# A change to a kernel

A Trainium2 kernel in Tile. Each change is traced through the code before it is run; then its result is given, and at the end why.

## The inputs

From the reference program:

~~~python
D_MODEL = 1024
BATCH = 1
SEQ = 512
DEPTH = 1
EPS = 1e-6
NEG_INF = -1e30
FORCE_SCORE = 1e4
N_BRANCH = 3
GMLP_WIDTH = 1024
GMLP_GROUPS = 4
GMLP_GROUP_DIM = GMLP_WIDTH // GMLP_GROUPS
GMLP_CHUNK = 128
NSA_HEADS = 16
NSA_KV_GROUPS = 4
NSA_HEAD_DIM = 64
NSA_HPG = NSA_HEADS // NSA_KV_GROUPS
NSA_Q_WIDTH = NSA_HEADS * NSA_HEAD_DIM
NSA_KV_WIDTH = NSA_KV_GROUPS * NSA_HEAD_DIM
CMP_BLOCK = 32
CMP_STRIDE = 16
CMP_HIDDEN = 256
SEL_BLOCK = 64
SEL_TOP_N = 16
WINDOW = 512
NSA_Q_CHUNK = 64
RNN_WIDTH = 1024
RNN_HEADS = 16
RNN_HEAD_DIM = RNN_WIDTH // RNN_HEADS
CONV_WIDTH = 4
LRU_C = 8.0
D_FF = -(-8 * D_MODEL // (3 * 256)) * 256
IN_SPLITS = (GMLP_WIDTH, GMLP_WIDTH, NSA_Q_WIDTH, 6 * NSA_KV_WIDTH, N_BRANCH * NSA_HEADS, RNN_WIDTH, RNN_WIDTH, N_BRANCH * D_MODEL)
D_IN = sum(IN_SPLITS)
kernel_name = "hybrid_gmlp_nsa_rglru_block"
~~~

The reference program's inputs, by name, type and shape:

~~~text
x: float32 [1, 512, 1024]
g_pre_mix: float32 [1, 1024]
g_post_mix: float32 [1, 1024]
g_pre_ffn: float32 [1, 1024]
g_post_ffn: float32 [1, 1024]
w_in: float32 [1, 1024, 9776]
gmlp_ln_g: float32 [1, 1024]
gmlp_ln_b: float32 [1, 1024]
gmlp_ws: float32 [1, 4, 128, 128]
gmlp_bs: float32 [1, 4, 128]
nsa_pe_k: float32 [1, 32, 64]
nsa_pe_v: float32 [1, 32, 64]
nsa_wk1: float32 [1, 2048, 256]
nsa_wk2: float32 [1, 256, 64]
nsa_wv1: float32 [1, 2048, 256]
nsa_wv2: float32 [1, 256, 64]
rnn_conv_w: float32 [1, 4, 1024]
rnn_conv_b: float32 [1, 1024]
rnn_wa: float32 [1, 16, 64, 64]
rnn_ba: float32 [1, 1024]
rnn_wx: float32 [1, 16, 64, 64]
rnn_bx: float32 [1, 1024]
rnn_lam: float32 [1, 1024]
w_br_a: float32 [1, 1024, 1024]
w_br_b: float32 [1, 1024, 1024]
w_br_c: float32 [1, 1024, 1024]
w_o: float32 [1, 1024, 1024]
w_ffn_in: float32 [1, 1024, 5632]
w_ffn_out: float32 [1, 2816, 1024]
~~~

## The kernel

This version passes the check below. Parts that the changes do not touch are left out, as marked.

~~~python
from contextlib import ExitStack, nullcontext
import concourse.bass as bass
import concourse.tile as tile
from concourse import mybir
from concourse._compat import with_exitstack
import concourse._compat as _compat
def _quiet(msg, *args, **kwargs):
    pass
_compat.warn_once_per_call_stack = _quiet
_compat.log.warn_once_per_call_stack = _quiet
try:
    import concourse.bass as _b
    _b.log.warn_once_per_call_stack = _quiet
except Exception:
    pass
F32 = mybir.dt.float32
F32R = mybir.dt.float32r
I32 = mybir.dt.int32
AF = mybir.ActivationFunctionType
OP = mybir.AluOpType
PSUM = bass.MemoryType.PSUM
S = 512
D = 1024
NK = 8
G = 4
NCMP = 31
NFF = 22
EPS = 1e-6
GELU_K = 0.044715
GELU_C = 0.7978845608028654
V_PRE, V_POST, V_PREF, V_POSTF, V_LNG, V_LNB = 0, 8, 16, 24, 32, 40
V_CW, V_CB, V_BA, V_BX, V_LAM = 48, 80, 88, 96, 104
NVEC = 112
T_XR, T_U, T_CMP, T_QKV, T_MG = 0, 16, 24, 28, 40
OUT_SHAPE = (S, D)
@with_exitstack
def hybrid_block(ctx: ExitStack, tc: tile.TileContext, A, out):
    nc = tc.nc
    V, SC, GP, PE, SY = nc.vector, nc.scalar, nc.gpsimd, nc.tensor, nc.sync
    const = ctx.enter_context(tc.tile_pool(name="const", bufs=1))
    mid = ctx.enter_context(tc.tile_pool(name="mid", bufs=1))
    stage = ctx.enter_context(tc.tile_pool(name="stage", bufs=2))
    merge = ctx.enter_context(tc.tile_pool(name="merge", bufs=1))
    wts = ctx.enter_context(tc.tile_pool(name="wts", bufs=2))
    big = ctx.enter_context(tc.tile_pool(name="big", bufs=1))
    early = tc.tile_pool(name="early", bufs=1)
    shared = early.__enter__()
    phase = [None]
    TAGS = {"h": 4, "y": 4, "m": 2}
    PHASES = ({"slab": 3, "wab": 2, "vt": 2, "xc": 1}, {"q": 2, "k": 1, "v": 1, "P": 2, "yb": 2, "mask": 1}, {"mo": 4, "x": 2, "gb": 1, "f": 1, "w2": 1})
    BANKS = [{"mm": 6, "tr": 2}, {"mm": 3, "sc": 2, "tr": 2, "o": 1}, {"mm": 6, "tr": 2}]
    psum = [None, None, None]
    def next_banks(i):
        if psum[0]:
            psum[0].__exit__(None, None, None)
        psum[0] = tc.tile_pool(name=f"psum{i}", bufs=1, space=PSUM, reuse_waits="tile")
        psum[1:] = psum[0].__enter__(), BANKS[i]
    def next_phase(i):
        if phase[0]:
            phase[0].__exit__(None, None, None)
        if i == 2:
            early.__exit__(None, None, None)
        phase[0] = tc.tile_pool(name=f"phase{i}", bufs=1, reuse_waits="tile")
        pool = phase[0].__enter__()
        for t in PHASES[i]:
            phase_pool[t] = (pool, PHASES[i][t])
    phase_pool = {}
    cnt = [0]
    def nm(s):
        cnt[0] += 1
        return f"{s}_{cnt[0]}"
    def slab(name, dt=F32, tag="slab", shape=(4, S)):
        pool, bufs = (merge if tag == "m" else big, TAGS[tag]) if tag in TAGS else phase_pool[tag]
        return pool.tile([128, *shape], dt, tag=tag, name=nm(name), bufs=bufs)
    def row(name, dt=F32, tag="row"):
        return mid.tile([128, S], dt, tag=tag, name=nm(name), bufs={"row": 6, "q32": 2, "tg": 2}[tag])
    def bank(tag):
        return psum[1].tile([128, S], F32, tag=tag, name=nm(tag), bufs=psum[2][tag])
    class Pair:
        def __init__(self, name, dt=F32, tag="slab"):
            self.t = [slab(name, dt, tag) for _ in range(2)]
        def __getitem__(self, k):
            return self.t[k // 4][:, k % 4, :]
    def f32(ap):
        return ap.bitcast(F32)
    def split(src, hi, lo, lo_eng=None):
        res["hi"] = SC.activation(hi, src, AF.Copy)
        e = lo_eng or V
        if e is GP:
            GP.tensor_sub(lo, src, f32(hi))
        else:
            res["lo"] = V.tensor_sub(lo, src, f32(hi))
    res = {}
    wlist = []
    def w_in(*tiles):
        wlist.extend((A["w_in"][t], None) for t in tiles)
    wlist += [(A["w_v"][i], None) for i in range(8)]
    w_in(T_CMP, *range(T_XR, T_XR + 8, 2))
    wlist.append((A["w_gate"], "gate"))
    w_in(*range(T_XR + 1, T_XR + 8, 2), T_CMP + 1, *range(T_XR + 8, T_XR + 16, 2), *range(T_XR + 9, T_XR + 16, 2),
         T_CMP + 2, T_CMP + 3)
    w_in(T_MG + 16, T_MG + 17)
    for j in range(8):
        wlist.append((A["w_br"][2, j], None))
        if j < 6:
            w_in(T_MG + 18 + j)
    w_in(*range(T_U, T_U + 8), *range(T_QKV, T_QKV + 3))
    wlist += [(A["w_vp"][0, i], None) for i in range(2)]
    FILL = (3, 2, 3, 8)
    fill = []
    for j in range(8):
        fill += [(A["w_in"][T_MG + j], None), (A["w_br"][0, j], None)]
    for g in range(G):
        wlist += fill[:FILL[g]]
        fill = fill[FILL[g]:]
        if g < G - 1:
            w_in(*range(T_QKV + 3 * g + 3, T_QKV + 3 * g + 6))
        if g == 1:
            wlist += [(A["w_vp"][1, i], None) for i in range(2)]
    w_in(T_MG + 8, T_MG + 9)
    for j in range(8):
        wlist.append((A["w_br"][1, j], None))
        if j < 6:
            w_in(T_MG + 10 + j)
    wlist += [(A["w_o"][k], t) for k, t in enumerate(["h"] * 4 + ["f"] + ["m"] * 2 + [None])]
    HEAD, LASTV = 2, 2
    wlist += [(A["w_fi"][i], "h" if i < 4 else None) for i in range(2 * HEAD)]
    W0 = len(wlist) - 2 * HEAD
    wlimit = [len(wlist)]
    NQ, NP = 4, NFF // 2
    NS = 2 * NQ
    fo = {}
    for n in (1, 2, 5, 6, 3, 7, 4):
        if n == 4:
            wlist += [(A["w_fo"][NP + i], None) for i in range(NS, NP)]
        wlist += [((n, q), None) for q in range(NQ)]
    wlist += [(A["w_fo"][i], None) for i in range(NS, NP)]
    wready = {}
    wnext = [0]
    wfirst = []
    def wload(upto):
        while wnext[0] < min(upto, wlimit[0]):
            i = wnext[0]
            ap, tag = wlist[i]
            if isinstance(ap, tuple):
                hi = wts.tile([128, 1024], F32R, tag="hi", name=nm("hi"), bufs=3)
                lo = wts.tile([128, 1024], F32R, tag="lo", name=nm("lo"), bufs=3)
                fo["prep"](*ap, hi, lo)
                wready[i] = (hi, lo)
                wnext[0] += 1
                continue
            raw = stage.tile([128, 1024], F32, tag="raw", name=nm("raw"), bufs=2)
            parts = [slice(0, 512), slice(512, 1024)] if i == 0 else [slice(0, 1024)]
            for n, p in enumerate(parts):
                (SC if i == n == 0 else SY).dma_start(raw[:, p], ap[:, p])
                if i == 0:
                    x_in(n + 1)
            if tag == "gate":
                hi = lo = wts.tile([128, 1024], F32R, tag="hi", name=nm("hi"), bufs=3)
                SC.activation(hi, raw, AF.Copy)
                r, h = (t.rearrange("p (k m) -> p k m", m=128)[:, :, 64:] for t in (raw, hi))
                V.tensor_sub(h, r, f32(h))
                wready[i] = (hi, lo)
                wnext[0] += 1
                continue
            if tag:
                u = slab("u", F32R, tag, (2, 1024))
                hi, lo = u[:, 0], u[:, 1]
            else:
                hi = wts.tile([128, 1024], F32R, tag="hi", name=nm("hi"), bufs=3)
                lo = wts.tile([128, 1024], F32R, tag="lo", name=nm("lo"), bufs=3)
            todo = [(raw[:, p], hi[:, p], lo[:, p], V) for p in parts]
            if i == 0:
                wfirst.extend(todo)
            else:
                split(*todo[0])
            wready[i] = (hi, lo)
            wnext[0] += 1
    wcur = [0]
    def unit():
        i = wcur[0]
        wcur[0] += 1
        wload(i + 3)
        return wready.pop(i)
    def passes(ps, hi, lo, xh, xl, m=128, n0=0, n1=S):
        t = 0
        for k in range(NK):
            for w, x in ((hi, xh), (hi, xl), (lo, xh)):
                res["mm"] = PE.matmul(ps[:m, n0:n1], w[:, k * 128:k * 128 + m], x[k][:, n0:n1], start=(t == 0),
                          stop=(t == 3 * NK - 1))
                t += 1
                if t % 6 == 0 and t < 3 * NK:
                    yield
    def matrix(ps, xh, xl, m=128):
        hi, lo = unit()
        yield from passes(ps, hi, lo, xh, xl, m)
    next_phase(0)
    next_banks(0)
    def const0(shape, name):
        return phase_pool["slab"][0].tile(shape, F32, name=name, bufs=1)
    xt = Pair("xt", tag="m")
    def x_in(k):
        SY.dma_start(xt[k], A["xT"][:, k, :])
    x_in(0)
    vec = const0([128, NVEC], "vec")
    SY.dma_start(vec, A["vec"])
    wload(1)
    ones = const0([128, 128], "ones")
    V.memset(ones, 1.0)
    warm = const.tile([128, 1], F32, name="warm")
    V.memset(warm, 0.0)
    SC.activation(warm, warm, AF.Exp)
    ident = const.tile([128, 128], F32, name="ident")
    GP.memset(ident, 0.0)
    GP.affine_select(ident, ident, pattern=[[-1, 128]], compare_op=OP.not_equal, fill=1.0,
                     base=0, channel_multiplier=1)
    cmask = shared.tile([128, 4, 32], F32, name="cmask")
    GP.memset(cmask, 0.0)
    GP.affine_select(cmask, cmask, pattern=[[128, 4], [-16, 32]], compare_op=OP.is_ge,
                     fill=-1e30, base=-31, channel_multiplier=1)
    V.memset(cmask[:, :, 31:32], -1e30)
    seen = const.tile([128, 1], F32, name="seen")
    GP.memset(seen, 1.0)
    GP.affine_select(seen, seen, pattern=[[0, 1]], compare_op=OP.is_ge, fill=0.0, base=-31,
                     channel_multiplier=1)
    def rsqrt(dst, src, n, scale, eps):
        a = const.tile([128, 8], F32, tag="rs_a", name=nm("rs_a"), bufs=2)[:, :n]
        ib = const.tile([128, 8], I32, tag="rs_i", name=nm("rs_i"), bufs=2)[:, :n]
        t = const.tile([128, 8], F32, tag="rs_t", name=nm("rs_t"), bufs=2)[:, :n]
        V.tensor_scalar(a, src, scale, eps, op0=OP.mult, op1=OP.add)
        V.tensor_scalar(ib, a.bitcast(I32), 1, None, op0=OP.logical_shift_right)
        V.tensor_scalar(dst.bitcast(I32), ib, -1.0, float(0x5F3759DF), op0=OP.mult, op1=OP.add)
        for _ in range(3):
            V.tensor_mul(t, dst, dst)
            V.scalar_tensor_tensor(t, t, -0.5, a, op0=OP.mult, op1=OP.mult)
            V.scalar_tensor_tensor(dst, t, 1.5, dst, op0=OP.add, op1=OP.mult)
    def rsqrt2(dst, src, n, under=None):
        a = const.tile([128, 8], F32, tag="rs_a", name=nm("rs_a"), bufs=2)[:, :n]
        t = const.tile([128, 8], F32, tag="rs_t", name=nm("rs_t"), bufs=2)
# ... lines 240 to 250 left out
    def spread(ps, col):
        for c in range(4):
            PE.matmul(ps[:, c * 128:(c + 1) * 128], col[:, c:c + 1].to_broadcast([128, 128]), ident,
                      start=True, stop=True)
# ... lines 255 to 259 left out
    def scaled(k):
        g = vec[:, V_PRE + k:V_PRE + k + 1]
        SC.activation(gh[k], xt[k], AF.Copy, scale=g)
        V.scalar_tensor_tensor(gl[k], xt[k], g, f32(gh[k]), op0=OP.mult, op1=OP.subtract)
    x_in(3)
    for k in range(2):
        scaled(k)
        split(*wfirst.pop(0))
    wload(2)
    for k in range(4, NK):
# ... lines 270 to 272 left out
    wload(3)
    xr = [slab("xrow", shape=(2, D)) for _ in range(2)]
    SY.dma_start(xr[0], A["x"][:, 0:2, :])
    wload(4)
    SY.dma_start(xr[1], A["x"][:, 2:4, :])
    for k in range(4, NK):
        scaled(k)
    ssx = const.tile([128, 4], F32, name="ssx")
    rstd = const.tile([128, 4], F32, name="rstd")
    rmul = const.tile([128, 3, 4], F32, name="rmul")
    rbs = row("rbs")
    half = const0([128, 3, 8], "half")
    def norm():
# ... lines 286 to 303 left out
        for k in range(NK):
            t = row("h32")
            V.scalar_tensor_tensor(t, xt[k], vec[:, V_PRE + k:V_PRE + k + 1], rbs, op0=OP.mult, op1=OP.mult)
            split(t, hh[k], hl[k])
            yield
        V.tensor_scalar(half[:, 0], vec[:, V_BX:V_BX + 8], 0.5, None, op0=OP.mult)
# ... lines 310 to 337 left out
    def gelu2(x, dst, c=None):
        s = row("gs")
        SC.activation(s, x, AF.Square, scale=GELU_K ** 0.5 if c is None else rmul[:, 0, c:c + 1])
        V.scalar_tensor_tensor(s, s, 1.0, x, op0=OP.add, op1=OP.mult)
        SC.activation(s, s, AF.Tanh, scale=GELU_C if c is None else rmul[:, 1, c:c + 1])
        V.scalar_tensor_tensor(dst, s, 1.0, x, op0=OP.add, op1=OP.mult)
    wab = {}
    def load_wab():
        raw = slab("wabr", shape=(2, NK, 128))
        SY.dma_start(raw, A["wab"])
        hi = slab("wabh", F32R, "wab", (2, NK, 128))
        lo = slab("wabl", F32R, "wab", (2, NK, 128))
        wab["hi"], wab["lo"] = hi, lo
        for _ in range(4):
            yield
        for k in range(0, NK, 2):
            split(raw[:, :, k:k + 2], hi[:, :, k:k + 2], lo[:, :, k:k + 2])
            yield
    yc = {}
# ... lines 357 to 364 left out
        def cw(w):
            return vec[:, V_CW + 8 * w + k:V_CW + 8 * w + k + 1]
# ... lines 367 to 404 left out
    def rg_tile(b, c):
        ps = bank("mm")
        yield from matrix(ps, hh, hl)
        gelu2(ps, rec[b]["GG"][:, c, :])
        rec[b]["gelu"] = c + 1
    def rec_out(b):
        yc["h", b], yc["l", b] = slab("ych", F32R, "y"), slab("ycl", F32R, "y")
        for c in range(4):
            while rec[b].get("gelu", 0) <= c:
                yield
            y = row("yc32")
            V.tensor_mul(y, rec[b]["TI"][:, c, :], rec[b]["GG"][:, c, :])
            split(y, yc["h", b][:, c, :], yc["l", b][:, c, :])
            yield
# ... lines 419 to 424 left out
        GP.affine_select(wsT, wsT, pattern=[[0, G], [1, 128]], compare_op=OP.is_ge, fill=0.0,
                         base=0, channel_multiplier=-1)
# ... lines 427 to 437 left out
        def product(c, i, kk, t, hi, lo):
            k = 2 * i + kk
            x, w = ((gh, hi), (gl, hi), (gh, lo))[t]
            res["mm"] = PE.matmul(b[c], x[k][:, c * 128:(c + 1) * 128], w[:, kk * 512:kk * 512 + 512],
                                  start=(k == 0 and t == 0), stop=(k == NK - 1 and t == 2))
# ... lines 443 to 464 left out
    def v_norm():
        st = const0([128, 4, 2, 6], "bnst")
        ag = const.tile([128, 4, 2], F32, name="bnag")
        sd = const.tile([128, 2, 4], F32, name="bnsd")
# ... lines 469 to 483 left out
    def u_tile(j):
# ... lines 485 to 496 left out
        cb = shared.tile([128, 1, 128], F32, tag="cb", name=nm("cb"), bufs=2)
# ... lines 498 to 507 left out
    gates = shared.tile([128, 4, 64], F32, name="gates")
    kcb = shared.tile([128, G, 64], F32, name="kcb")
    vch = shared.tile([128, S], F32R, name="vch")
    vcl = shared.tile([128, S], F32R, name="vcl")
# ... lines 512 to 532 left out
    def cmp_tile(i):
# ... lines 534 to 537 left out
        X = comp[kv]
# ... lines 539 to 551 left out
    def compress(kv):
# ... lines 553 to 555 left out
        w2 = const0([128, 2, 64], nm("cw2"))
# ... lines 557 to 559 left out
        X = [slab("x1", shape=(G, 8, 32)), comp[kv]]
# ... lines 561 to 580 left out
        V.scalar_tensor_tensor(t, t, 1.0, pv, op0=OP.add, op1=OP.mult)
        SC.activation(t, t, AF.Tanh, scale=GELU_C)
        V.scalar_tensor_tensor(h, t, 1.0, pv, op0=OP.add, op1=OP.mult)
# ... lines 584 to 611 left out
    at = {}
    done = set()
    yb = {}
    def q_tile(g, p):
        if p == 0:
            at[g] = dict(q=slab("q", F32R, "q"), q32=[None, None])
        Q = at[g]["q"]
# ... lines 619 to 629 left out
    def k_tile(g):
        K = slab("K", F32R, "k", (2, 2, S))
        at[g]["k"] = K
        ps = bank("mm")
        yield from matrix(ps, hh, hl)
        for br in range(2):
            src = ps[64 * br:64 * br + 64]
            for h in range(2):
                SC.activation(K[64 * h:64 * h + 64, 0, br, :], src, AF.Copy)
            for h in range(2):
                V.tensor_sub(K[64 * h:64 * h + 64, 1, br, :], src, f32(K[64 * br:64 * br + 64, 0, br, :]))
        yield
    def v_pair(n):
        us = [unit() for _ in range(2)]
        bs = [bank("mm") for _ in range(2)]
        for c in range(4):
# ... lines 646 to 654 left out
            if c == 1:
                while n == 1 and 1 not in done:
                    yield
                VV = slab("V", F32R, "v", (4, 2, 2, 2, 64))
# ... lines 659 to 665 left out
    def cmp_attn(g):
# ... lines 667 to 674 left out
        P = row("pc").rearrange("p (a h n) -> p a h n", a=4, h=4)
        P3 = P.rearrange("p a h n -> p (a h) n")
        st = mid.tile([128, 2, 4, 4], F32, tag="pcst", name=nm("pcst"), bufs=2)
# ... lines 678 to 681 left out
        V.tensor_reduce(s0, P3, axis=mybir.AxisListType.X, op=OP.max)
# ... lines 683 to 686 left out
        V.tensor_reduce(s0, P3, axis=mybir.AxisListType.X, op=OP.add)
# ... lines 688 to 694 left out
        PT = [row("pct", F32R) for _ in range(2)]
# ... lines 696 to 707 left out
    class Unit:
        po = {}
        def __init__(self, g, a, brs):
            self.g, self.a, self.brs, self.n = g, a, brs, 128 * (a + 1)
            self.blocks = [(br, kt) for br in brs for kt in range(a + 1)]
            self.pt = {}
        def part(self, j, br):
            o = self.brs.index(br) * self.n
            return self.T[:, j, o:o + self.n]
        def scores(self, j):
            g, a, n, brs = self.g, self.a, self.n, self.brs
            w = len(brs)
            if j == 0:
                self.T = slab("P", tag="P")
                self.st = mid.tile([128, 3, 4, w], F32, tag="ast", name=nm("ast"), bufs=3)
# ... lines 723 to 746 left out
        def turn(self, br, kt):
            pt = bank("tr")
            for j in range(4):
                PE.transpose(pt[:, j * 128:(j + 1) * 128], self.part(j, br)[:, kt * 128:(kt + 1) * 128], ident)
            ph, pl = row("ph", F32R), row("pl", F32R)
            split(pt, ph, pl)
            self.pt[br, kt] = ph, pl
        def values(self, br, kt):
# ... lines 755 to 759 left out
            for t, x in enumerate((ph, pl)):
                PE.matmul(po, VV[:, kt, g % 2, br].rearrange("p i d -> p (i d)"), x,
                          start=(br == 0 and kt == 0 and t == 0), stop=(br == 1 and kt == a and t == 1))
            if br == 1 and kt == a:
                o = Unit.po.pop((g, a)).rearrange("p (c r q) -> p c r q", c=2, r=2)
                for r in range(2):
# ... lines 766 to 769 left out
    def mask_in():
        mask[0] = slab("mask", tag="mask", shape=(S,))
        GP.memset(mask[0], 0.0)
        GP.affine_select(mask[0][:, 384:], mask[0][:, 384:], pattern=[[-1, 128]], compare_op=OP.is_ge,
                         fill=-1e30, base=0, channel_multiplier=1)
    def attention(fills):
        slot = [0]
        LAG_T, LAG_V, LAG_C, LAG_K = 3, 3, 4, 3
        def steps(g, slots):
            units = [Unit(g, 0, (0, 1)), Unit(g, 1, (0, 1))] + [Unit(g, a, (br,)) for a in range(2, 4) for br in range(2)]
            SQ = [(n, j) for n in range(len(units)) for j in range(4)]
            TQ = [(n, b) for n, u in enumerate(units) for b in u.blocks]
            VQ = list(TQ)
# ... lines 783 to 786 left out
            while SQ or TQ or VQ:
# ... lines 788 to 791 left out
                while room > 0:
                    if VQ and tslot.get(VQ[0], 1e9) + LAG_V <= t and g in cmp_done:
                        n, b = VQ.pop(0)
                        units[n].values(*b)
                        c = 0.43
                    elif TQ and sdone.get(TQ[0][0], 1e9) + LAG_T <= t and len(TQ) + 3 > len(VQ):
                        n, b = TQ.pop(0)
                        units[n].turn(*b)
# ... lines 800 to 802 left out
                        c = 0.41
                    elif SQ and ns < 2 and (SQ[0][0] < 2 or SQ[0][0] - 2 in tdone):
                        n, j = SQ.pop(0)
                        ns += 1
# ... lines 807 to 818 left out
        def cmp_step():
            wait[0] += 1
            if wait[0] % LAG_C == 0:
                next(nxt[0], None)
        def compressed(g):
            yield from cmp_attn(g)
            cmp_done.add(g)
        for g, fill in enumerate(fills):
# ... lines 827 to 830 left out
            for kind, gen in fill:
                while kind == "k" and more:
                    more = next(body, False)
                    slot[0] += 1
                    cmp_step()
                for _ in gen:
                    slot[0] += 1
                    age += 1
                    cmp_step()
                    if age > LAG_K and next(body, None) is None:
                        more = False
                        done.add(g)
# ... lines 843 to 851 left out
    def yb_split(tile, k0, k1):
        if k0 == 0:
            yb["h"], yb["l"] = Pair("ybh", F32R, "y"), Pair("ybl", F32R, "y")
        ks = list(range(k0, k1))
        for w in tile:
            if ks:
                k = ks.pop(0)
                split(yb["y"][k], yb["h"][k], yb["l"][k])
            yield w
        for k in ks:
            split(yb["y"][k], yb["h"][k], yb["l"][k])
    mg = {}
    def gate_part(b, j):
        ps = bank("mm")
        yield from matrix(ps, hh, hl)
        t = row("tg", tag="tg")
        mg[b, j] = t
        res["tanh"] = SC.activation(t, ps, AF.Tanh, scale=0.5)
    def branch_part(b, j, y):
        ps = bank("mm")
        yield from matrix(ps, y["h"], y["l"])
        if "m" not in mg:
            mg["m"] = Pair("merged", tag="m")
        t = mg.pop((b, j))
# ... lines 876 to 878 left out
        else:
            V.scalar_tensor_tensor(t, t, 1.0, ps, op0=OP.add, op1=OP.mult)
            V.tensor_add(m, m, t)
            if b == "b":
                if j == 0:
                    mg["h"], mg["l"] = Pair("mh", F32R, "mo"), Pair("ml", F32R, "mo")
                split(m, mg["h"][j], mg["l"][j])
    def rows_in():
        gb = slab("gb", tag="gb", shape=(2, D))
        res["gb"] = gb
        SC.dma_start(gb[:, 0], bass.AP(tensor=A["grow"].tensor, offset=A["grow"].offset, ap=[[0, 128], [1, D]]))
# ... lines 890 to 892 left out
        V.tensor_scalar(gb[:, 1], gb[:, 1], -0.5, None, op0=OP.mult)
        xs = [slab("xr", tag="x", shape=(2, D)) for _ in range(2)]
        for i in range(2):
            SC.dma_start(xs[i], A["x"][:, 2 * i:2 * i + 2, :])
        res["x"] = [xs[c // 2][:, c % 2, :] for c in range(4)]
        res["ss"] = const.tile([128, 4, 4], F32, name="ss")
# ... lines 899 to 901 left out
    def wo_pass(c0):
# ... lines 903 to 906 left out
        for k in range(NK):
# ... lines 908 to 910 left out
            for c in (c0, c0 + 1):
                q = slice(c * 128, (c + 1) * 128)
                for f in range(2):
                    fs = slice(f * 512, f * 512 + 512)
                    for t, (x, w) in enumerate(((mg["h"], hi), (mg["h"], lo), (mg["l"], hi))):
                        res["mm"] = PE.matmul(b[c, f], x[k][:, q], w[:, fs], start=(k == 0 and t == 0),
                                  stop=(k == NK - 1 and t == 2))
                yield
        res["wo", c0] = b
    ff = {"h": {}, "l": {}, "r": []}
    def wo_norm(c0):
# ... lines 922 to 950 left out
        for f in range(2):
            for c in cs:
                n = row("xn")
                fs = slice(f * 512, f * 512 + 512)
                res["xn"] = V.scalar_tensor_tensor(n, res["x"][c][:, fs], ss[:, 3, c:c + 1], gb[:, 1, fs],
                                       op0=OP.mult, op1=OP.mult)
                pt = res.pop("pt", None) or bank("tr")
# ... lines 958 to 960 left out
                q = slice(c * 128, (c + 1) * 128)
                if c == c0 and f == 0:
                    ff["x", c0 // 2] = slab("xf", tag="m" if c0 else "f", shape=(2, 4, 256))
                t = ff["x", c0 // 2][:, f, :, (c - c0) * 128:(c - c0) * 128 + 128]
                SC.activation(t, pt.rearrange("p (k t) -> p k t", k=4), AF.Copy)
                split(t, res["fh"].t[f][:, :, q], res["fl"].t[f][:, :, q])
                if c0 == 0:
                    res["fhi"] = res["hi"]
                yield 1
                if c0 and (c, f) == (c0, 1):
                    yield 1
    def f_raw(j):
        if j % 4 == 0:
            ff["t"] = ff["slab", j // 4] = (ff["f0"] if j == 0 else slab("f", tag=["f", "gb"][j // 4 - 1]) if j < 12 else
                       ff["hf"][j // 4 - 3] if j < 20 else ff["raw"][1].rearrange("p u (a n) -> p (u a) n", n=S))
        ff["r"].append(ff["t"][:, j % 4, :])
        return ff["r"][j]
    def ffn_out(j, pg, pu):
        s = row("silu")
        res["silu"] = SC.activation(s, pg, AF.Silu)
        V.tensor_mul(f_raw(j), s, pu)
    def f_split(i):
        t = slab("fs", F32R, "w2" if i == NS else "y", (2, 2, S))
        for j in range(2):
            ff["h"][2 * i + j], ff["l"][2 * i + j] = t[:, j, 0, :], t[:, j, 1, :]
            split(ff["r"][2 * i + j], t[:, j, 0, :], t[:, j, 1, :])
    def ffn_head(n):
        us, bs = [], []
        for i in range(2 * n):
            us.append(unit())
            bs.append(bank("mm"))
            yield from passes(bs[i], *us[i], res["fh"], res["fl"], n1=256)
            yield
        z, y = ff["zy"] = bank("mm")[:, :256], bank("mm")
        yield from product_parts(z, n, "a11", 11)
        yield from product_parts(y[:, :256], n, "a12", 21)
        for j in range(n):
            for k0 in range(0, NK, 4):
                for i in (2 * j, 2 * j + 1):
                    hi, lo = us[i]
                    for k in range(k0, k0 + 4):
                        for t, (w, x) in enumerate(((hi, res["fh"]), (hi, res["fl"]), (lo, res["fh"]))):
                            PE.matmul(bs[i][:, 256:], w[:, k * 128:k * 128 + 128], x[k][:, 256:], start=(k == t == 0),
                                      stop=(k == NK - 1 and t == 2))
                        if k % 2:
                            yield
            ffn_out(j, bs[2 * j], bs[2 * j + 1])
    def tokens():
        x1, x2 = ff["x", 0], ff["x", 1]
        b11, b21, b12, b22 = (x.rearrange("p h k t -> p h (k t)")[:, i] for x in (x1, x2) for i in range(2))
        src = {1: b11, 2: b22, 3: b12, 4: b21}
        t = {n: slab("t", F32R, "mo", (2, 4, 256)) for n in (1, 2, 3, 4)}
        ff["b"].update({n: (t[n][:, 0], t[n][:, 1]) for n in t})
        def make(n):
            if n == 1:
                V.tensor_sub(b11, b11, b12)
            elif n == 3:
                V.scalar_tensor_tensor(b12, b12, -1.0, b22, op0=OP.mult, op1=OP.subtract)
            elif n == 2:
                V.tensor_sub(b22, b22, b11)
            else:
                V.tensor_sub(b21, b21, b22)
        def halve(n):
            split(src[n], *(t[n].rearrange("p i k t -> p i (k t)")[:, i] for i in range(2)))
        return make, halve
    def first_weights():
        ff["raw"] = [slab("rawp", tag="w2", shape=(2, 1024))]
        pair_load(HEAD)
        for _ in range(9):
            yield
        w = [tuple(wts.tile([128, 1024], F32R, tag=t, name=nm(t), bufs=3) for t in ("hi", "lo")) for _ in range(3)]
        ff["ring"] = w
        ff["prep"] = pair_prep(HEAD)
        for _ in range(4):
            next(ff["prep"])
            yield
    def last_weights():
        for _ in range(4):
            yield
        with tc.issue_after(res["xr"].ins), tc.issue_after(res["root0"].ins):
            next(ff["prep"], None)
        yield
        while ("x", 1) not in ff:
            yield
        ff["f0"] = slab("f", tag="m")
        yield
    def begin_pairs():
        make, halve = tokens()
        make(1)
        yield 1
        halve(1)
        yield 1
        pair_buffers()
# ... lines 1054 to 1056 left out
        yield 1
        halve(2)
        yield 1
        halve(3)
        make(4)
        ff["raw"].append(slab("rawp", tag="m", shape=(2, 1024)))
        pair_load(HEAD + 1)
        yield 1
        yield 1
        halve(4)
        yield 1
    wa = {}
    def pair_buffers():
        first = slab("f", tag="h")
        ff["unit"] = [slab("u", F32R, "h", (2, 1024)) for _ in range(2)]
        ff["hf"] = [first, slab("f", tag="h")]
        ff["ring"] += [(u[:, 0], u[:, 1]) for u in ff["unit"]]
    def pair_load(j):
        if HEAD <= j < NFF:
            SY.dma_start(ff["raw"][(j - HEAD) % 2], A["w_fi"][2 * j:2 * j + 2].rearrange("u p n -> p u n"))
    def pair_prep(j):
        if j >= NFF:
            return
        raw = ff["raw"][(j - HEAD) % 2]
        r4 = raw.rearrange("p u (h n) -> p (u h) n", h=2)
        a11, a12, a21, a22 = (r4[:, i] for i in range(4))
        g = [ff["ring"][(3 * (j - HEAD) + i) % 5] for i in range(3)]
        w = wa[j] = {}
        def halves(u, *names):
            for i, n in enumerate(names):
                w[n] = tuple(t[:, 512 * i:512 * i + 512] for t in u)
        split(raw[:, 0], *g[0])
        halves(g[0], "a11", "a12")
        s13 = stage.tile([128, 1024], F32, tag="raw", name=nm("s13"), bufs=2)
        V.tensor_tensor(s13.rearrange("p (i n) -> p i n", i=2), r4[:, 0:4:3], a21[:, None, :].to_broadcast([128, 2, 512]),
                        op=OP.subtract)
        yield
        split(s13, *g[1])
        halves(g[1], "s3", "s1")
        yield
        w["a22"] = row("a22h", F32R, "tg"), row("a22l", F32R, "q32")
        split(a22, *w["a22"])
        V.tensor_add(a21, s13[:, 512:], a11)
        yield
        V.tensor_sub(a22, a12, a21)
        yield
        split(raw[:, 1], *g[2])
        halves(g[2], "s2", "s4")
        pair_load(j + 2)
        yield
    def product_parts(ps, j, a, b, start=True):
        (hi, lo), (xh, xl) = wa[j][a], ff["b"][b]
        for k in range(4):
            for t, (w, x) in enumerate(((hi, xh), (hi, xl), (lo, xh))):
                res["mm"] = PE.matmul(ps, w[:, k * 128:k * 128 + 128], x[:, k], start=(start and k == t == 0),
                                      stop=(k == 3 and t == 2), skip_group_check=True)
            if k % 2:
                yield
    def pairs():
        def product(*a):
            for _ in product_parts(*a):
                pass
        def last(j):
            z, r1, r2 = wa[j]["z"], wa[j]["r1"], wa[j]["r2"]
            product(z, j, "a22", 4, False)
            SC.activation(r2[:, :256], z, AF.Copy)
            V.tensor_mul(f_raw(j), r1, r2)
            del wa[j]
        for j in range(HEAD, NFF):
            prep = pair_prep(j + 1)
            z, y = ff["zy"] if j == HEAD else (bank("mm")[:, :256], bank("mm"))
            r1, r3 = row("r1"), row("r3")
            if j > HEAD:
                product(z, j, "a11", 11)
            SC.activation(r1[:, :256], z, AF.Copy)
            yield
            product(y[:, 256:], j, "s1", 1, j > HEAD)
            SC.activation(r3[:, :256], y[:, 256:], AF.Copy)
            if j == NFF - 1:
                down_load(0)
            next(prep, None)
            yield
            if j > HEAD:
                last(j - 1)
            next(prep, None)
            yield
            product(z, j, "s2", 2, False)
            SC.activation(r1[:, 256:], z, AF.Copy)
            if j == NFF - 1:
                down_load(1)
            next(prep, None)
            yield
            if j > HEAD:
                product(y[:, :256], j, "a12", 21, False)
            next(prep, None)
            yield
            product(y[:, 256:], j, "s4", 22, False)
            V.tensor_add(r1, y, r1)
            res["silu"] = SC.activation(r1, r1, AF.Silu)
            next(prep, None)
            yield
            r2 = row("r2")
            product(z, j, "s3", 3, False)
            SC.activation(r2[:, 256:], z, AF.Copy)
            V.tensor_add(r2[:, 256:], r2[:, 256:], r3[:, :256])
            wa[j].update(z=z, r1=r1, r2=r2)
            next(prep, None)
            yield
            if j >= NFF - NQ:
                fo_sum("s1", j - NFF + NQ)
                fo_sum("s3", j - NFF + NQ)
        wlimit[0] = len(wlist)
        wload(2 * HEAD + W0 + 1)
        ff["last"] = last
        yield
    def fo_rows(k, h, q):
        w = A["w_fo"][NP * h + 2 * q:NP * h + 2 * q + 2].rearrange("u p n -> p u n")
        return w[:, :, 512 * k:512 * k + 512]
    def down_load(m):
        t = slab("bs", tag="mo", shape=(2, 2, S))
        for i in range(2):
            q = 2 * (m % 2) + i
            fo["c" if m < 2 else "d", q] = t[:, i]
            SY.dma_start(t[:, i], fo_rows(m // 2, m // 2, q))
    def down_begin():
        s1 = slab("fs1", tag="w2", shape=(NQ, 2, 256))
        for q in range(NQ):
            f = ff["slab", q]
            for i in range(2):
                for h in range(2):
                    fo[f"a{h + 1}{i + 1}", q] = f[:, i:4:2, 256 * h:256 * h + 256]
            fo["s1", q] = s1[:, q]
        fo["n"] = 0
        fo["a"] = {}
        def prep(n, q, hi, lo):
            a, b, after = {1: ("a11", "c", (0, 1)), 2: ("a12", None, None), 5: ("s1", "c", (1, 1)),
                           6: ("a11", "c", (1, 0)), 3: ("a12", "d", (0, 1)), 7: ("a21", "d", None),
                           4: ("a22", "c", None)}[n]
            e = (2, 3, 0, 1)[fo["n"] % 4]
            fo["n"] += 1
            if b:
                src = fo[b, q]
            else:
                src = stage.tile([128, 2, S], F32, tag="raw", name=nm("raw"), bufs=2)
                SY.dma_start(src, fo_rows(1, 0, q))
            split(src, *(t.rearrange("p (i n) -> p i n", i=2) for t in (hi, lo)))
            if after:
                GP.dma_start(src, fo_rows(*after, q), accum_op=OP.add)
            u = ff["unit"][e // 2][:, e % 2].rearrange("p (l i t) -> p l i t", l=2, i=2)
            fo["a"][n, q] = u[:, 0], u[:, 1]
            split(fo[a, q], u[:, 0], u[:, 1])
        fo["prep"] = prep
    def fo_sum(name, q):
        if "prep" not in fo:
            down_begin()
        d, x, y, op = {"s1": ("s1", "a21", "a22", OP.subtract), "s3": ("a21", "a11", "a21", OP.subtract),
                       "s2": ("a11", "s1", "a11", OP.subtract), "s4": ("a12", "a12", "a11", OP.add)}[name]
        V.tensor_tensor(fo[d, q], fo[x, q], fo[y, q], op=op)
    def down():
        w, x, z = ([bank(t) for _ in range(2)] for t in ("tr", "mm", "mm"))
        y = []
        s1, s5 = [row("s1", tag="tg") for _ in range(2)], [row("s5", tag="q32") for _ in range(2)]
        late = slab("late", tag="y")
        s12, res["gf"] = ([late[:, i + m] for m in range(2)] for i in (0, 2))
        begun = set()
        with tc.issue_after(res["silu"].ins):
            SC.activation(warm, warm, AF.Sqrt)
        def mac(ps, *ops):
            for i, (a, b) in enumerate(ops):
                PE.matmul(ps, a, b, start=id(ps) not in begun, stop=i == len(ops) - 1, skip_group_check=True)
                begun.add(id(ps))
        def block(h, c, i, hi, lo):
            ps = {(0, 0): y, (0, 1): w, (1, 0): z, (1, 1): x}[c // 2, h][c % 2]
            q = slice(c * 128, (c + 1) * 128)
            for kk in range(2):
                ah, al = ff["h"][2 * i + kk][:, q], ff["l"][2 * i + kk][:, q]
                bh, bl = (t[:, kk * 512:kk * 512 + 512] for t in (hi, lo))
                mac(ps, (ah, bh), (ah, bl), (al, bh))
        def product(n, q):
            ps = {1: z, 6: z, 7: z, 4: z, 2: y, 5: w, 3: w}[n]
            bh, bl = unit()
            ah, al = fo["a"].pop((n, q))
            for i in range(2):
                f = slice(512 * i, 512 * i + 512)
                for m in range(2):
                    t = slice(128 * m, 128 * m + 128)
                    mac(ps[m], (ah[:, i, t], bh[:, f]), (ah[:, i, t], bl[:, f]), (al[:, i, t], bh[:, f]))
        def plain(h, i):
            u = unit()
            for c in range(4):
                block(h, c, i, *u)
        def close(h, c):
            ss = res["ss"]
            if "y" not in res:
                res["y"] = Pair("yo", tag="mo")
            yo = res["y"].t[h][:, c, :]
            ps, s = {(0, 0): (y, s1), (0, 1): (w, s12), (1, 0): (z, None), (1, 1): (x, s5)}[c // 2, h]
            j = row("junk")
            if s:
                V.tensor_add(yo, ps[c % 2], s[c % 2])
                SC.activation(j, yo, AF.Square, accum_out=ss[:, h, c:c + 1])
                V.tensor_mul(yo, yo, res["gf"][h])
            else:
                SC.activation(j, ps[c % 2], AF.Square, accum_out=ss[:, h, c:c + 1])
                V.tensor_mul(yo, ps[c % 2], res["gf"][h])
            if h == 1:
                V.tensor_scalar(ss[:, 3, c:c + 1], ss[:, 1, c:c + 1], 1.0 / D, EPS, op0=OP.mult, op1=OP.add)
                return
            t = const.tile([128, 3], F32, tag="cl", name=nm("cl"), bufs=2)
            root, a, u = (t[:, i:i + 1] for i in range(3))
            r = ss[:, 2, c:c + 1]
            SC.activation(root, ss[:, 0, c:c + 1], AF.Sqrt, scale=1.0 / D, bias=ss[:, 3, c:c + 1])
            V.tensor_scalar(a, ss[:, 0, c:c + 1], 1.0 / D, ss[:, 3, c:c + 1], op0=OP.mult, op1=OP.add)
            V.reciprocal(r, root)
            V.scalar_tensor_tensor(u, r, a, r, op0=OP.mult, op1=OP.mult)
            V.scalar_tensor_tensor(r, u, -3.0, r, op0=OP.add, op1=OP.mult)
            cut = [(0, 0, 512), (1, 0, 512)] if c < 3 else [(0, 0, 512), (1, 0, 256), (1, 256, 512)]
            for n, (i, lo, hi) in enumerate(cut):
                yo = res["y"].t[i][:, c, lo:hi]
                fs = slice(i * 512 + lo, i * 512 + hi)
                V.scalar_tensor_tensor(yo, yo, r, res["x"][c][:, fs], op0=OP.mult, op1=OP.add)
                (SC if n == 1 else SY).dma_start(out[c * 128:(c + 1) * 128, fs], yo)
        def products(n, *work):
            work = list(work)
            for q in range(NQ):
                product(n, q)
                for f in work[-(-q * len(work) // NQ):-(-(q + 1) * len(work) // NQ)]:
                    f[0](*f[1:])
        def sums(name):
            return [(fo_sum, name, q) for q in range(NQ)]
        def vector(i):
            SC.dma_start(res["gf"][i], bass.AP(tensor=A["grow"].tensor, offset=A["grow"].offset + 2 * D + 512 * i,
                                               ap=[[0, 128], [1, 512]]))
        def halve(i):
            V.tensor_scalar(res["gf"][i], res["gf"][i], -0.5, None, op0=OP.mult)
        def bridge():
            ff["last"](NFF - 1)
            y.extend(bank("mm") for _ in range(2))
        products(1, (bridge,))
        for m in range(2):
            SC.activation(s1[m], z[m], AF.Copy)
        products(2, *sums("s2"))
        products(5, (down_load, 2), *sums("s4"), (down_load, 3))
        for m in range(2):
            SC.activation(s5[m], w[m], AF.Copy)
        products(6, (f_split, NS), (vector, 0), (f_split, NS + 1), (vector, 1))
        for m in range(2):
            SC.activation(s12[m], z[m], AF.Copy, scale=-1.0)
        products(3, (f_split, NS + 2))
        products(7, (halve, 0), (halve, 1))
        for m in range(2):
            V.tensor_sub(s5[m], s5[m], z[m])
        for i in range(NS, NP):
            plain(1, i)
        for c in range(4):
            close(1, c)
        products(4)
        us = [unit() for _ in range(NS, NP)]
        for c in range(4):
            for i, u in enumerate(us):
                block(0, c, NS + i, *u)
            close(0, c)
    def run(main, side=None, rate=1.0):
        credit = 0.0
        late = []
        for m in main:
            for w in m:
                for x in late:
                    x[0] -= 1
                if late and late[0][0] <= 0:
                    if next(late[0][1], 0) == 0:
                        late.pop(0)
                if w:
                    late.append([w, m])
                    break
                credit += rate
                while side is not None and credit >= 1.0:
                    credit -= 1.0
                    if next(side, 0) == 0:
                        side = None
            credit += rate
        for _, m in late:
            for _ in m:
                pass
        if side is not None:
            for _ in side:
                pass
    def seq(*gens):
        for g in gens:
            for _ in g:
                yield 1
    def both(a, b):
        for _ in a:
            next(b, None)
            yield 1
        for _ in b:
            yield 1
    def four(tile, b):
        return [tile(b, c) for c in range(4)]
    def qkv(g):
        return [q_tile(g, 0), q_tile(g, 1), k_tile(g)] + ([v_pair(g // 2)] if g % 2 == 0 else [])
    def branch(b, y, j0=0, j1=8):
        r = []
        for j in range(j0, j1):
            r += [gate_part(b, j), branch_part(b, j, y)]
        return r
    def ahead_of(b, y):
        return [x for j in range(8) for x in [branch_part(b, j, y)] + ([gate_part(b, j + 2)] if j < 6 else [])]
    run([v_half(0), v_half(1), cmp_tile(0)], seq(norm(), load_wab()))
    run(four(xr_tile, 0) + [gate_tile()])
# ... lines 1367 to 1379 left out
    for g in range(G):
        fills.append(fill[:FILL[g]])
        fill = fill[FILL[g]:]
        if g < G - 1:
# ... lines 1384 to 1401 left out
def _tiles(w):
    k, n = w.shape
    return w.reshape(k // 128, 128, n // 128, 128).transpose(2, 1, 0, 3)
def _cols(v):
    return v.reshape(-1, 128).T
def _layout(inp):
    import numpy as np
# ... lines 1409 to 1419 left out
    w = f["w_in"]
    u, v, q, kv, ng, xr, rg, mgate = np.split(w, np.cumsum([1024, 1024, 1024, 1536, 48, 1024, 1024]), axis=1)
    kc, vc, ks, vs, kw, vw = np.split(kv, 6, axis=1)
    parts = []
    for c in range(8):
        parts += [xr[:, 128 * c:128 * c + 128], rg[:, 128 * c:128 * c + 128]]
    parts += [u, kc, vc]
    for g in range(G):
        s = slice(64 * g, 64 * g + 64)
        parts += [q[:, 256 * g:256 * g + 256], ks[:, s], kw[:, s]]
    parts.append(mgate)
    a["w_in"] = _tiles(np.concatenate(parts, axis=1)).reshape(-1, 128, 1024)
    vp = np.stack([vs.reshape(D, G, 64), vw.reshape(D, G, 64)], axis=2)
# ... lines 1433 to 1439 left out
    fi = _tiles(f["w_ffn_in"])
    a["w_fi"] = np.stack([fi[:NFF], fi[NFF:]], axis=1).reshape(2 * NFF, 128, 1024)
    a["w_fo"] = f["w_ffn_out"].reshape(11, 2, 128, 2, 512).transpose(3, 0, 2, 1, 4).reshape(22, 128, 1024)
    a["grow"] = np.stack([f[n] for n in ("g_post_mix", "g_pre_ffn", "g_post_ffn")])
    wab = np.zeros((128, 2, NK, 128), w.dtype)
# ... lines 1445 to 1449 left out
    a["wsT"] = f["gmlp_ws"].transpose(2, 0, 1)
    a["bs"] = np.broadcast_to(f["gmlp_bs"][None], (128, G, 128))
    a["cw1"] = np.stack([f[n].reshape(16, 128, 256).transpose(1, 0, 2) for n in ("nsa_wk1", "nsa_wv1")])
    a["cw2"] = np.stack([f[n].reshape(2, 128, 64).transpose(1, 0, 2) for n in ("nsa_wk2", "nsa_wv2")])
    pes = []
    for n in ("nsa_pe_k", "nsa_pe_v"):
        pt = f[n].T
        pes.append(np.concatenate([pt, np.roll(pt, -1, axis=1)], axis=0))
    a["cpe"] = np.stack(pes)
    return {k: np.ascontiguousarray(v) for k, v in a.items()}
def kernel(**inputs):
    import numpy as _np
# ... lines 1462 to 1466 left out
    for name, a in arrays.items():
        feed[f"in_{name}"] = a
        aps[name] = nc.dram_tensor(f"in_{name}", a.shape, mybir.dt.from_np(a.dtype), kind="ExternalInput").ap()
    out = nc.dram_tensor("out", (S, D), F32, kind="ExternalOutput").ap()
    with tile.TileContext(nc) as tc:
        hybrid_block(tc, aps, out)
    r = _run(nc, [feed], core_ids=[0])
    return r.results[0]["out"][None]
~~~

## The check

Each version is built for the chip and then run in the instruction-level simulator with its race detector on. The run must end, and the outputs must be finite and agree with the reference within bounds. A version can fail by a data race, a semaphore race, a deadlock, NaN or inf, wrong values, a read of memory that it has not written, or a refusal by the build. The simulator fills memory that was never written with NaN and refuses most reads of bytes that still belong to an earlier tile. Tile gives a tile its slot at its first write; tiles of one tag take their slots in the order in which the code first writes them, while other ready work may be reordered; a deadlock over slots is found when the kernel is built. The race detector takes semaphore waits and drains, with what follows from them, as order. Queue order serves between TensorE's matmuls and transposes, except in the row-tile case below; on another engine it does not order a compute instruction's write after an earlier compute instruction's read, whatever the distance. It also counts as data races, when nothing orders them, two engines on one PSUM bank and 32-partition quadrant, reads included; two matmuls from different row tiles of one tiling mode into one bank and quadrant; and two Pool instructions in which different Q7 cores both read or both write the same 16 partitions, the cores being counted from each operand's start partition. A wait on an engine's compute instruction covers its earlier compute instructions. Most reads of SBUF or PSUM bytes last written under another tensor's name are refused, padding included.

## Change 1, to the kernel above

~~~diff
--- before.py
+++ after.py
@@ -130,9 +130,9 @@
     NQ, NP = 4, NFF // 2
     NS = 2 * NQ
     fo = {}
-    for n in (1, 2, 5, 6, 3, 7, 4):
-        if n == 4:
-            wlist += [(A["w_fo"][NP + i], None) for i in range(NS, NP)]
+    for n in (1, 2, 5, 3, 6, 7, 4):
+        if n in (6, 7, 4):
+            wlist.append((A["w_fo"][NP + NS + (6, 7, 4).index(n)], None))
         wlist += [((n, q), None) for q in range(NQ)]
     wlist += [(A["w_fo"][i], None) for i in range(NS, NP)]
     wready = {}
@@ -980,7 +980,7 @@
         res["silu"] = SC.activation(s, pg, AF.Silu)
         V.tensor_mul(f_raw(j), s, pu)
     def f_split(i):
-        t = slab("fs", F32R, "w2" if i == NS else "y", (2, 2, S))
+        t = slab("fs", F32R, "mo" if i == NP - 1 else "y", (2, 2, S))
         for j in range(2):
             ff["h"][2 * i + j], ff["l"][2 * i + j] = t[:, j, 0, :], t[:, j, 1, :]
             split(ff["r"][2 * i + j], t[:, j, 0, :], t[:, j, 1, :])
@@ -1126,14 +1126,18 @@
             prep = pair_prep(j + 1)
             z, y = ff["zy"] if j == HEAD else (bank("mm")[:, :256], bank("mm"))
             r1, r3 = row("r1"), row("r3")
+            if j == NFF - 2:
+                down_load("c", 0, "w2")
             if j > HEAD:
                 product(z, j, "a11", 11)
+            if j == NFF - 1:
+                down_load("c", 2, "y")
             SC.activation(r1[:, :256], z, AF.Copy)
             yield
             product(y[:, 256:], j, "s1", 1, j > HEAD)
             SC.activation(r3[:, :256], y[:, 256:], AF.Copy)
             if j == NFF - 1:
-                down_load(0)
+                down_load("b", 0, "mo")
             next(prep, None)
             yield
             if j > HEAD:
@@ -1143,7 +1147,7 @@
             product(z, j, "s2", 2, False)
             SC.activation(r1[:, 256:], z, AF.Copy)
             if j == NFF - 1:
-                down_load(1)
+                down_load("b", 2, "mo")
             next(prep, None)
             yield
             if j > HEAD:
@@ -1162,9 +1166,9 @@
             wa[j].update(z=z, r1=r1, r2=r2)
             next(prep, None)
             yield
-            if j >= NFF - NQ:
-                fo_sum("s1", j - NFF + NQ)
-                fo_sum("s3", j - NFF + NQ)
+            q = (j - 6) // 4
+            if q >= 0 and j % 4 in (2, 3):
+                fo_sum(("s1", "s3")[j % 4 - 2], q)
         wlimit[0] = len(wlist)
         wload(2 * HEAD + W0 + 1)
         ff["last"] = last
@@ -1172,36 +1176,28 @@
     def fo_rows(k, h, q):
         w = A["w_fo"][NP * h + 2 * q:NP * h + 2 * q + 2].rearrange("u p n -> p u n")
         return w[:, :, 512 * k:512 * k + 512]
-    def down_load(m):
-        t = slab("bs", tag="mo", shape=(2, 2, S))
+    def down_load(name, q, tag):
+        t = slab("bs", tag=tag, shape=(2, 2, S))
+        k, h = {"c": (0, 0), "b": (1, 0), "d": (1, 1)}[name]
         for i in range(2):
-            q = 2 * (m % 2) + i
-            fo["c" if m < 2 else "d", q] = t[:, i]
-            SY.dma_start(t[:, i], fo_rows(m // 2, m // 2, q))
+            fo[name, q + i] = t[:, i]
+            (GP if name == "d" else SY).dma_start(t[:, i], fo_rows(k, h, q + i))
+    def down_add(name, q, k, h):
+        GP.dma_start(fo[name, q], fo_rows(k, h, q), accum_op=OP.add)
     def down_begin():
         s1 = slab("fs1", tag="w2", shape=(NQ, 2, 256))
-        for q in range(NQ):
-            f = ff["slab", q]
-            for i in range(2):
-                for h in range(2):
-                    fo[f"a{h + 1}{i + 1}", q] = f[:, i:4:2, 256 * h:256 * h + 256]
-            fo["s1", q] = s1[:, q]
+        fo["s1"] = s1
         fo["n"] = 0
         fo["a"] = {}
         def prep(n, q, hi, lo):
-            a, b, after = {1: ("a11", "c", (0, 1)), 2: ("a12", None, None), 5: ("s1", "c", (1, 1)),
+            a, b, after = {1: ("a11", "c", (0, 1)), 2: ("a12", "b", None), 5: ("s1", "c", (1, 1)),
                            6: ("a11", "c", (1, 0)), 3: ("a12", "d", (0, 1)), 7: ("a21", "d", None),
                            4: ("a22", "c", None)}[n]
             e = (2, 3, 0, 1)[fo["n"] % 4]
             fo["n"] += 1
-            if b:
-                src = fo[b, q]
-            else:
-                src = stage.tile([128, 2, S], F32, tag="raw", name=nm("raw"), bufs=2)
-                SY.dma_start(src, fo_rows(1, 0, q))
-            split(src, *(t.rearrange("p (i n) -> p i n", i=2) for t in (hi, lo)))
+            split(fo[b, q], *(t.rearrange("p (i n) -> p i n", i=2) for t in (hi, lo)))
             if after:
-                GP.dma_start(src, fo_rows(*after, q), accum_op=OP.add)
+                down_add(b, q, *after)
             u = ff["unit"][e // 2][:, e % 2].rearrange("p (l i t) -> p l i t", l=2, i=2)
             fo["a"][n, q] = u[:, 0], u[:, 1]
             split(fo[a, q], u[:, 0], u[:, 1])
@@ -1209,6 +1205,11 @@
     def fo_sum(name, q):
         if "prep" not in fo:
             down_begin()
+        if ("s1", q) not in fo:
+            for i in range(2):
+                for h in range(2):
+                    fo[f"a{h + 1}{i + 1}", q] = ff["slab", q][:, i:4:2, 256 * h:256 * h + 256]
+            fo["s1", q] = fo["s1"][:, q]
         d, x, y, op = {"s1": ("s1", "a21", "a22", OP.subtract), "s3": ("a21", "a11", "a21", OP.subtract),
                        "s2": ("a11", "s1", "a11", OP.subtract), "s4": ("a12", "a12", "a11", OP.add)}[name]
         V.tensor_tensor(fo[d, q], fo[x, q], fo[y, q], op=op)
@@ -1295,22 +1296,23 @@
         products(1, (bridge,))
         for m in range(2):
             SC.activation(s1[m], z[m], AF.Copy)
+        for q in (0, 2):
+            down_load("d", q, "mo")
         products(2, *sums("s2"))
-        products(5, (down_load, 2), *sums("s4"), (down_load, 3))
+        products(5, *sums("s4"))
         for m in range(2):
             SC.activation(s5[m], w[m], AF.Copy)
-        products(6, (f_split, NS), (vector, 0), (f_split, NS + 1), (vector, 1))
+        products(3, (f_split, NS), (vector, 0), (f_split, NS + 1), (vector, 1))
+        plain(1, NS)
+        products(6, (f_split, NS + 2), (halve, 0), (halve, 1))
         for m in range(2):
             SC.activation(s12[m], z[m], AF.Copy, scale=-1.0)
-        products(3, (f_split, NS + 2))
-        products(7, (halve, 0), (halve, 1))
+        plain(1, NS + 1)
+        products(7)
         for m in range(2):
             V.tensor_sub(s5[m], s5[m], z[m])
-        for i in range(NS, NP):
-            plain(1, i)
-        for c in range(4):
-            close(1, c)
-        products(4)
+        plain(1, NS + 2)
+        products(4, *((close, 1, c) for c in range(4)))
         us = [unit() for _ in range(NS, NP)]
         for c in range(4):
             for i, u in enumerate(us):
~~~

### Trace

1. The diff, hunk by hunk.
- wlist: unit order becomes 1, 2, 5, 3, W(NP+8), 6, W(NP+9), 7, W(NP+10), 4, then `w_fo[8..10]`.
- `f_split`: tag goes from "w2"/"y" to "mo" for i = 10 and "y" for i = 8, 9.
- `pairs`: `down_load("c", 0, "w2")` at j = 20; `("c", 2, "y")`, `("b", 0, "mo")` and `("b", 2, "mo")` at j = 21.
- `pairs`, sums: s1/s3 go from j = 18..21 to j%4 in (2, 3) with q = (j-6)//4.
- `down_load`, `down_add`, `down_begin`, `prep`: loads are keyed by name, "b" replaces a staged load, and `fo["s1"]` holds the fs1 slab, still tagged "w2".
- `fo_sum`: the a-views for q are made lazily.
- `down`: products 3 and 6 are swapped, the `plain` calls are interleaved, the closes of h = 1 move into products(4), and the "d" loads move earlier.

2. Does consumption match the list? `products(1)`, 2, 5, 3, `plain(1, NS)`, 6, `plain(1, NS+1)`, 7, `plain(1, NS+2)`, 4, then three `unit()` calls. `(6, 7, 4).index(n)` gives 0, 1, 2, hence NP+8, NP+9, NP+10. The two orders agree one for one.

3. Is s4 written before product 3 is prepared? `wload(i + 3)` prepares two units ahead. `product(5, 2)` prepares (3,0), and s4 q = 0 was emitted after `product(5, 0)`. `product(5, 3)` prepares (3,1), after s4 q = 1. (3,2) and (3,3) come in `product(3, 0)` and `product(3, 1)`, after all four sums. s2 comes after every (1,q) preparation and before (6,0). The order of values holds.

4. Do the operands B keep their values? "c" is (0,0) and "d" is (1,1), as before. "b" is `fo_rows(1, 0, q)`, the rows that used to be staged. The uses of c stay 1, 5, 6, 4, and those of d stay 3, 7, each with the same `after`. The accumulating loads are still issued from GpSimd, where the Trainium skill's DMA page says accumulation during DMA must be issued. No value changes here.

5. PSUM. `block` with h = 1 uses w for c = 0, 1 and x for c = 2, 3, so an interleaved `plain(1, ...)` does not touch z. z gathers 1, 6, 7, 4 with its copies at the same points. w gets 5, is copied to s5, then gets 3 and the tails. Closes of h = 1 read w, x, s12 and s5, all finished before products(4). Each close falls after its operands.

6. Are the sums early enough in their data? At j = 6, q = 0, which needs f rows 0..3; `last(j - 1)` has run up to 5. At j = 18, q = 3 needs rows 12..15, also written. `(j - 6) // 4` is -1 for j = 2..5, and those are skipped. At j = 7, 11, 15, 19 the s3 of q = 0..3 is emitted. The operands exist.

7. Which tiles now take tag "w2"? `PHASES[2]` has `"w2": 1`, one slot of 8 KiB, which no hunk changes. In the order of first writes in the code:
- `ff["raw"] = [slab("rawp", tag="w2", ...)]`, written by `pair_load(HEAD)`.
- `s1 = slab("fs1", tag="w2", ...)`, first written by `fo_sum("s1", 0)` at the end of j = 6.
- "bs" for c, q = 0, 1, from `down_load("c", 0, "w2")` at j = 20.
Before the change the third was `f_split(NS)` in products(6), after the last reader of s1.

8. Can fs1 get its slot? raw[0] serves even j; its last use is `pair_prep(20)`, run in j = 19. The s1 write emitted at j = 6 must be held past it. `pair_prep(8)` to `pair_prep(20)` do not read s1, and s3 only overwrites a21 of the f slabs, so other ready work can pass the held sums. The passing version also wrote fs1, at j = 18, before that last use. The wait ends once raw[0] is released, so this one is not circular.

9. Can c (q = 0, 1) get the slot after fs1? It must wait for the last reader of fs1. The readers are `fo_sum("s2", q)`, where `x` is "s1", and `prep(5, q)`, which does `split(fo[a, q], u[:, 0], u[:, 1])` with a = "s1". All four quarters lie in one tile, so release needs (5,3) too. The question is whether any of these can run without c.

10. Follow `prep(5, 0)`. `e = (2, 3, 0, 1)[fo["n"] % 4]`: n = 0 for (1,0) gives e = 2; n = 4 for (2,0) gives e = 2; n = 8 for (5,0) gives e = 2. So the split of s1 for (5,0) writes the quarter of `ff["unit"]` that `product(2, 0)` reads. That quarter was written by `prep(2, 0)`, which must come after `product(1, 0)` has read its earlier contents.
`product(1, 0)` multiplies by `bh, bl`, which `prep(1, 0)` makes with `split(fo["c", 0], ...)`. `fo["c", 0]` is the "bs" tile in "w2", whose load waits for the slot.

11. The cycle is then: load of c q = 0 → slot of fs1 → read of s1 by `prep(5, 0)` → reuse of unit quarter 2 after `product(2, 0)` → `prep(2, 0)` after `product(1, 0)` → `fo["c", 0]` → load of c q = 0. Could reordering break it? Every arrow is a data dependence, a reuse of a named tile, or the sole slot. Could c take the slot before fs1? Tiles of one tag are first written in code order, and j = 6 precedes j = 20. The cycle stands on every schedule.

12. Remaining tags, briefly. "y" has four slots: c q = 2, 3, then fs 8, late, fs 9; the yb tiles are earlier. "mo" has four: b and d replace the four t tiles, fs 10 follows, then the two yo tiles, each behind a tile whose last reader comes earlier in the code. `begin_pairs` and the callers are partly left out, but add no slot to "w2". No second fault appears here.

13. Forecast. Values, unit order and PSUM groups look consistent. The one fault is the "w2" slot: fs1 is now first written at j = 6 and lives until (5,3), while c q = 0, 1 wants the same single slot and is needed by the first product of the down projection. This is met when slots are given, at build time, before any simulation. The version should fail as a deadlock over slots.

Verdict before the run: it deadlocks (chance of passing: 4 in 100).

### Result

The version deadlocked.

~~~text
DeadlockException: Deadlock detected!
Tile bs_1339_9029 (needed by I-9030, InstDMACopy from kernel.py::1184) is waiting for a slot of tag 'w2' of pool 'phase2' (bufs=1); all of that tag's slots are held by fs1_1229_7547.
Tile raw_1424_9798 (needed by I-9799, InstDMACopy from kernel.py::155) is waiting for a slot of tag 'raw' of pool 'stage' (bufs=2); all of that tag's slots are held by raw_1400_9575, raw_1413_9693.
Tile fs_1410_9668 (needed by I-9669, InstActivation from kernel.py::87) is waiting for a slot of tag 'mo' of pool 'phase2' (bufs=4); all of that tag's slots are held by bs_1349_9173, bs_1350_9203, bs_1377_9365, bs_1378_9368.
If the tiles on a line above must be live at the same time, raise bufs= for their tag or give some of them another tag.
  line 1473, in kernel: with tile.TileContext(nc) as tc:
~~~

## Trying a fix

Step 11 already found this cycle: bs_1339, the first c load, waits for the only 'w2' slot, held by fs1_1229, whose reader prep(5, 0) sits behind the first product. The 'raw' and 'mo' lines are followers. fs1 needs another tag; "y" can reuse it for fs 9 afterwards.

~~~diff
--- before.py
+++ after.py
@@ -1186,5 +1186,5 @@
         GP.dma_start(fo[name, q], fo_rows(k, h, q), accum_op=OP.add)
     def down_begin():
-        s1 = slab("fs1", tag="w2", shape=(NQ, 2, 256))
+        s1 = slab("fs1", tag="y", shape=(NQ, 2, 256))
         fo["s1"] = s1
         fo["n"] = 0
~~~

With fs1 out of "w2", c follows raw[0]. "y" takes fs1, c q = 2, fs 8 and late in four slots; fs 9 follows fs1, whose last reader (5,3) is earlier. The token tiles likely fill "y" until products of j = 21, so the sums may wait long, but those products never read them. The left-out holders of "y" are the main risk, then a hidden second fault; a pass is likelier. Chance of passing: 77 in 100.

The patched version passed the check.

The run confirms that `fs1` on "y" removes the deadlock and that nothing behind it fails; it was not run on a chip. The patch cures the fault: `fs1` no longer stands in front of c in "w2". It gives up no load of the change; when the s1 and s3 sums can start now depends on the holders of "y". The tiles that `tokens()` makes are not among those holders: its printed line tags them "mo". That other tiles fill "y" until j = 21 is a guess at left-out lines, and no run shows it.

## Why change 1 failed

The deciding rule comes from the check's text: tiles of one tag are first written in code order. With one slot, the later tile waits for every reader of the earlier one, so none of those readers may need the later tile's data. Before the change c lay in "mo", and what followed `fs1` in "w2" was the tile of `f_split(NS)` in products(6), after the last reader of `fs1`.

On a chip. The build stops while the instructions are being ordered, so no program exists and nothing reaches a chip.

The trace in hindsight. Steps 7 to 11 decided it, and they hold: one slot, its order of first writes, and the chain from `prep(5, 0)` back to `fo["c", 0]`. The counts recompute: n = 0, 4, 8 all give e = 2, and `wload(i + 3)` runs two units ahead. The message settles step 8's doubt, since `fs1` did get the slot after `rawp`, and with it step 11's question of which tile comes first. Step 12 rests partly on left-out lines, but the patched version passed, so the waits on "raw" and "mo" were consequences of the same cycle.

To carry over. When a load is moved onto another tag, list that tag's tiles in order of first write, then check whether every reader of the tile whose slot the load must take can run without the data being loaded, following reused buffers as well as values.
